# A change to a kernel

A Trainium2 kernel in raw Bass. Each change is traced through the code before it is run; then its result is given, and at the end why.

## The inputs

From the reference program:

~~~python
D_MODEL = 2048
BATCH = 1
SEQ = 256
DEPTH = 1
D_CONV = 512
N_CONV_GROUPS = 4
D_ATT = 1024
N_HEADS = 8
HEAD_DIM = 128
D_CFM = 512
N_CFM_GROUPS = 4
D_MIX = D_CONV + D_ATT + D_CFM
D_IN = 3 * D_CONV + 3 * D_ATT + 2 * D_CFM
SHORT_CONV_W = 3
CFM_CONV_W = 31
MOBA_BLOCK = 256
MOBA_TOPK = 3
Q_CHUNK = 64
N_GROUPS = 4
EXPERTS_PER_GROUP = 8
N_EXPERTS = N_GROUPS * EXPERTS_PER_GROUP
TOPK_IN_GROUP = 2
D_EXPERT = 512
ROW_BLOCK = 128
EPS = 1e-6
NEG = -1e30
kernel_name = 'hymba_parallel_conv_moba_conformer_hmoe'
_drawn_inputs = setup_inputs
def setup_inputs(seed: int = 0) -> dict:
    key = jax.random.key(seed)
    ks = jax.random.split(key, 20)
    L, D = DEPTH, D_MODEL
    def nrm(k, shape, scale):
        return jax.random.normal(k, shape, jnp.float32) * scale
    return {
        'x': nrm(ks[0], (BATCH, SEQ, D), 1.0),
        'norm1_g': 1.0 + nrm(ks[1], (L, D), 0.01),
        'w_in': nrm(ks[2], (L, D, D_IN), D ** -0.5),
        'conv_a_w': nrm(ks[3], (L, SHORT_CONV_W, D_CONV), SHORT_CONV_W ** -0.5),
        'conv_c_w': nrm(ks[4], (L, CFM_CONV_W, D_CFM), CFM_CONV_W ** -0.5),
        'conv_c_b': nrm(ks[5], (L, D_CFM), 0.01),
        'ln_c_g': 1.0 + nrm(ks[6], (L, D_CFM), 0.01),
        'ln_c_b': nrm(ks[7], (L, D_CFM), 0.01),
        'w_out': nrm(ks[8], (L, D_MIX, D), D_MIX ** -0.5),
        'norm2_g': 1.0 + nrm(ks[9], (L, D), 0.01),
        'router_g_w': nrm(ks[10], (L, D, N_GROUPS), D ** -0.5),
        'router_g_b': nrm(ks[11], (L, N_GROUPS), 0.01),
        'router_e_w': nrm(ks[12], (L, D, N_EXPERTS), D ** -0.5),
        'router_e_b': nrm(ks[13], (L, N_EXPERTS), 0.01),
        'w_gate': nrm(ks[14], (L, N_EXPERTS, D, D_EXPERT), D ** -0.5),
        'w_up': nrm(ks[15], (L, N_EXPERTS, D, D_EXPERT), D ** -0.5),
        'w_down': nrm(ks[16], (L, N_EXPERTS, D_EXPERT, D), D_EXPERT ** -0.5),
        'final_g': 1.0 + nrm(ks[17], (D,), 0.01),
    }
def setup_inputs(seed=0):
    import zlib
    import numpy as np
    out = dict(_drawn_inputs(seed))
    spreads = {}
    factors = {'norm1_g': 2.909,
     'conv_c_b': 3.441,
     'ln_c_g': 14.004,
     'ln_c_b': 49.054,
     'norm2_g': 3.218,
     'router_g_b': 8.883,
     'router_e_b': 19.693,
     'final_g': 180.779}
    for name, (base, spread) in spreads.items():
        noise = np.random.default_rng([zlib.crc32(name.encode()), seed]).standard_normal(out[name].shape)
        drawn = base * np.exp(spread * noise) if base else spread * noise
        out[name] = __import__('jax').numpy.asarray(drawn.astype(out[name].dtype))
    for name, factor in factors.items():
        out[name] = (out[name] * factor).astype(out[name].dtype)
    return out
~~~

## The kernel

This version passes the check below. Parts that the changes do not touch are left out, as marked.

~~~python
from contextlib import ExitStack
import concourse.bass as bass
from concourse import mybir
ALU = mybir.AluOpType
ACT = mybir.ActivationFunctionType
AX = mybir.AxisListType
F32 = mybir.dt.float32
F32R = mybir.dt.float32r
I32 = mybir.dt.int32
U32 = mybir.dt.uint32
P = 128
S = 256
T = S // P
D = 2048
C = D // P
NB = 512
# ... lines 17 to 20 left out
GROUPS, PER_GROUP = 4, 8
E = GROUPS * PER_GROUP
SLOTS = 2 * S
OVER = 3
# ... lines 25 to 31 left out
N_FIRST = len(FIRST_BLOCKS)
N_HALVES = N_HEADS // HALF_HEADS
OUT_BLOCK0 = N_FIRST + 3 * N_HALVES
MOE_BLOCK0 = OUT_BLOCK0 + D // NB
# ... lines 36 to 41 left out
def hybrid_moe_program(nc, a, out, y_sorted):
    with ExitStack() as ctx:
        def sb(name, shape, dt=F32):
            return ctx.enter_context(nc.sbuf_tensor(name, shape, dt))
        def sem(name):
            return ctx.enter_context(nc.semaphore(name))
        x_tok = sb("x_tok", [P, T, D])
# ... lines 49 to 53 left out
        ZC = S + TAPS_A - 1
        HCW = S + TAPS_C - 1
        Q0, K0, V0 = 0, HALF_HEADS * S, 2 * HALF_HEADS * S
        CV0 = V0 + T * NB
# ... lines 58 to 62 left out
        zone_u = sb("zone_u", [P, max(Z0 + J * ZC, (C + 1) * SLOTS)])
        def u3(at, a_, b_, pat="p (a b) -> p a b"):
            return zone_u[:, at:at + a_ * b_].rearrange(pat, a=a_)
        hT_hi, hT_lo = (z[:, :].rearrange("p (c s) -> p c s", c=C) for z in (h_hi, h_lo))
        h_tok = u3(0, T, D)
# ... lines 68 to 73 stand in the diff
        sqT = u3(HC0, J, S)
        hcT, zT = u3(HC0, J, HCW), u3(Z0, J, ZC)
        logits, probs = u3(HC0, 2, SOFT), u3(HC0 + 2 * SOFT, 2, SOFT)
        probsT = zone_u[:, HC0 + 4 * SOFT:HC0 + 5 * SOFT]
        x_sorted = u3(0, C, SLOTS)
        x_sorted_pad = zone_u[:, C * SLOTS:C * SLOTS + P]
        win_hi, win_lo = (z[:, 0:C * P].rearrange("p (c n) -> p c n", c=C) for z in (h_hi, h_lo))
# ... lines 81 to 86 stand in the diff
        rstdT = sb("rstdT", [P, S])
# ... lines 88 to 102 stand in the diff
        over = sb("over", [P, 4, E])
        row_of = sb("row_of", [P, E + OVER])
        ramp = sb("ramp", [P, E])
        iota_row = sb("iota_row", [P, SLOTS])
        iota_p = sb("iota_p", [P, 1])
        start_i = sb("start_i", [1, E + OVER + 1], I32)
        over_i = sb("over_i", [1, 2 * OVER], I32)
        row_i = sb("row_i", [P, E + OVER], I32)
        row_now = sb("row_now", [P, 1], I32)
        slot_i = sb("slot_i", [P, 2 * T], I32)
        with ExitStack() as mixers:
            y_hi, y_lo = (mixers.enter_context(nc.sbuf_tensor(n, [P, C * S], F32R)) for n in ("y_hi", "y_lo"))
        y_rows = sb("y_rows", [P, D])
        silu_g = sb("silu_g", [P, NB])
        hidden = sb("hidden", [P, NB])
        final_w = sb("final_w", [P, D])
        yT_hi, yT_lo = (z[:, :].rearrange("p (c s) -> p c s", c=C) for z in (y_hi, y_lo))
        h2_hi, h2_lo = (z[:, :].rearrange("p (t d) -> p t d", t=T) for z in (y_hi, y_lo))
        h2_hi_c, h2_lo_c = (z[:, :].rearrange("p (t k c) -> p t c k", t=T, c=C) for z in (y_hi, y_lo))
        bank = [ctx.enter_context(nc.psum_tensor(f"bank{i}", [P, NB], F32)) for i in range(8)]
        x_loaded = [sem(f"x_loaded{t}") for t in range(T)]
        par_loaded = sem("par_loaded")
        router_loaded = sem("router_loaded")
        w_loaded = [sem(f"w_loaded{m}") for m in range(STAGES)]
        hi_made = sem("hi_made")
        lo_made = sem("lo_made")
# ... lines 129 to 138 stand in the diff
        turned = sem("turned")
        turned_h2 = sem("turned_h2")
        h2_lo_made = sem("h2_lo_made")
# ... lines 142 to 156 left out
        h2_hi_made = sem("h2_hi_made")
# ... lines 158 to 176 left out
        mixed_added = sem("mixed_added")
# ... lines 178 to 188 left out
        tables_ready = sem("tables_ready")
# ... lines 190 to 197 left out
        store_started = sem("store_started")
        rows_free = sem("rows_free")
        fg_loaded = sem("fg_loaded")
# ... lines 201 to 206 stand in the diff
        def col(i, n=1):
            return small[:, i:i + n]
        SS, MS, RT_, RSTD = col(0, 2), col(2, 2), col(4, 2), col(6, 2)
        NMAX, ESUM, ERCP = small[:, 8:12], small[:, 12:16], small[:, 16:20]
        GM, GS, GR, PGRP, KM4 = (col(20 + 2 * i, 2) for i in range(5))
        EM, ES, ER, Q1, Q2, KM8 = (col(30 + 2 * i, 2) for i in range(6))
        GATE1, GATE2, TOP = col(42, 2), col(44, 2), col(46, 2)
        SLOT = small[:, 48:52]
        KOV, NONE = small[:, 52:55], small[:, 55:58]
# ... lines 216 to 218 left out
        CM = C // STAGES
        def chunk(n):
            return n + 1
        def columns(w, c0):
            return [w[:, m * CM:(m + 1) * CM, bass.ds(c0, NB)] for m in range(STAGES)]
# ... lines 224 to 226 left out
        def load(sp, b, chunks):
            for m, src in enumerate(chunks):
                if not (isinstance(b, int) and b == 0):
                    sp.wait_ge(lo_made, chunk(4 * b + (m - 4)))
                dst = stage[m][:, :]
                if len(src.shape) == 3:
                    dst = dst.rearrange("p (c n) -> p c n", c=CM)
                sp.dma_start(dst, src).then_inc(w_loaded[m], 16)
        def split_hi(act, b, br, m):
            act.wait_ge(w_loaded[m], b * 16 + 16)
            if not (isinstance(b, int) and 4 * b + m < PARTS):
                act.wait_ge(used, chunk(4 * b + (m - PARTS)))
            nc.scalar.activation(w_hi[(br + m) % PARTS][:, :], stage[m][:, :], ACT.Copy).then_inc(hi_made, 1)
        def split_lo(dve, b, br, m):
            i = (br + m) % PARTS
            dve.wait_ge(hi_made, chunk(4 * b + m))
            nc.vector.tensor_tensor(w_lo[i][:, :], stage[m][:, :], w_hi[i][:, :].bitcast(F32),
                                    ALU.subtract).then_inc(lo_made, 1)
        def x_sorted_from(first):
            return zone_u[:, bass.ds(first, C * SLOTS)].rearrange("p (c n) -> p c n", c=C)[:, :, 0:P]
        def g_block(e):
            return e * 3 + (MOE_BLOCK0 - 1)
# ... lines 249 to 252 left out
        def _(sp):
            for t in range(T):
                sp.dma_start(x_tok[:, t, :], a["x"][0, t * P:(t + 1) * P, :]).then_inc(x_loaded[t], 16)
            for row, src in ((R_WA, a["conv_a_w"][0]), (R_WC, a["conv_c_w"][0]), (R_CB, a["conv_c_b"]),
                             (R_LG, a["ln_c_g"]), (R_LB, a["ln_c_b"])):
                sp.dma_start(par[row:row + src.shape[0], :], src).then_inc(par_loaded, 16)
            sp.dma_start(g1[:, :], a["norm1_g"][0].rearrange("(p c) -> p c", c=C)).then_inc(par_loaded, 16)
            for n, c0 in enumerate(FIRST_BLOCKS):
                load(sp, n, columns(w_in, c0))
                if n == 0:
# ... lines 263 to 270 stand in the diff
            for b in range(D // NB):
                load(sp, OUT_BLOCK0 + b, columns(w_out, b * NB))
            load(sp, MOE_BLOCK0, expert(0, 0))
            load(sp, MOE_BLOCK0 + 1, expert(1, 0))
            sp.wait_ge(sorted_done, C)
            sp.dma_start(final_w[:, :], a["final_g"].rearrange("(o d) -> o d", o=1).broadcast_to([P, D])).then_inc(fg_loaded, 16)
            with sp.Fori(1, E) as e:
                load(sp, g_block(e), expert(0, e))
                load(sp, g_block(e) + 1, expert(1, e))
                load(sp, g_block(e) + 2, expert(2, e - 1))
            load(sp, g_block(E), expert(2, E - 1))
            sp.wait_ge(tables_ready, 1)
            flag = sp.value_load(over_i[0:1, OVER:OVER + 1], min_val=0, max_val=E)
            with sp.If(flag > 0):
                with sp.Fori(E, E + OVER) as t:
                    e = sp.value_load(over_i[0:1, bass.ds(t - E, 1)], min_val=0, max_val=E - 1)
                    for which in range(3):
                        load(sp, over_block(t) + which, expert(which, e))
            for t in range(T):
                sp.wait_ge(fin_ready, t + 1)
                sp.dma_start(out[t * P:(t + 1) * P, :], x_tok[:, t, :]).then_inc(stored, 16)
            sp.wait_ge(stored, 16 * T)
        @block.gpsimd
        def _(pool):
            step = [0]
            def link(ins):
                step[0] += 1
# ... lines 298 to 303 stand in the diff
                               base=0, pattern=[[-1, P]], channel_multiplier=1).then_inc(consts, 1)
            pool.iota(bias_d[:, 0:P], pattern=[[1, P]], base=0, channel_multiplier=-1,
                      allow_small_or_imprecise_dtypes=True)
# ... lines 307 to 315 left out
            pool.iota(ramp[:, :], pattern=[[-1, E]], base=E, channel_multiplier=0,
                      allow_small_or_imprecise_dtypes=True).then_inc(consts, 1)
            pool.iota(iota_p[:, :], pattern=[[1, 1]], base=0, channel_multiplier=1,
# ... lines 319 to 324 stand in the diff
            def store_rows(t):
                pool.wait_ge(y_act, 2 * t + 4)
                pool.wait_ge(y_dve, 2 * t + 4)
                pool.wait_ge(row_ready, t + 1)
                pool.sem_inc(store_started, 1)
                pool.indirect_dma_start(
                    out=y_sorted, out_offset=bass.IndirectOffsetOnAxis(ap=row_now[:, 0:1], axis=0),
                    in_=y_rows[:, :], in_offset=None, bounds_check=SLOTS - 1, oob_is_err=False).then_inc(y_stored, 16)
                pool.wait_ge(y_stored, 16 * t + 16)
                pool.sem_inc(rows_free, 1)
            pool.wait_ge(tables_ready, 1)
            with pool.Fori(0, E) as e:
                store_rows(e)
            flag = pool.value_load(over_i[0:1, OVER:OVER + 1], min_val=0, max_val=E)
            with pool.If(flag > 0):
                with pool.Fori(E, E + OVER) as t:
                    store_rows(t)
            for t in range(T):
                for k in range(2):
                    pool.indirect_dma_start(
                        out=stage[k * T + t][:, :], out_offset=None, in_=y_sorted,
                        in_offset=bass.IndirectOffsetOnAxis(ap=slot_i[:, k * T + t:k * T + t + 1], axis=0),
                        bounds_check=SLOTS - 1, oob_is_err=True).then_inc(gathered[t], 16)
        @block.scalar
        def _(act):
            step = [0]
            def link(ins):
# ... lines 352 to 357 stand in the diff
            act.wait_ge(mean_sq, 1)
            nc.scalar.activation(RT_, MS, ACT.Sqrt).then_inc(root, 1)
            act.wait_ge(par_loaded, 16 * 6)
# ... lines 361 to 366 left out
            def split_block(b, br, between):
                split_hi(act, b, br, 0)
                split_hi(act, b, br, 1)
                between()
                split_hi(act, b, br, 2)
                split_hi(act, b, br, 3)
            def nothing():
# ... lines 374 to 389 left out
            for j in range(J):
                act.wait_ge(ln_centred, j + 1)
                nc.scalar.activation(sqT[:, j, :], cvT[:, j, :], ACT.Square).then_inc(ln_square, 1)
# ... lines 393 to 395 left out
            with act.Fori(0, N_HALVES) as f:
                b0 = f * 3 + N_FIRST
                def q_out():
                    act.wait_ge(used, chunk(4 * b0 + 3))
                    for j in range(J):
                        nc.scalar.activation(qT[:, j, :], bank[4 + j][:, 0:S], ACT.Copy, scale=float(P) ** -0.5).then_inc(proj_act, 1)
# ... lines 402 to 411 left out
                for h in range(HALF_HEADS):
                    b = h % 2
                    act.wait_ge(neg_max, f * HALF_HEADS + (h + 1))
                    for lo, hi, i in ((0, P, 0), (P, 3 * P, 1)):
                        nc.scalar.activation(probs[:, b, lo:hi], logits[:, b, lo:hi], ACT.Exp,
                                             bias=NMAX[:, 2 * b + i:2 * b + i + 1],
                                             accum_out=ESUM[:, 2 * b + i:2 * b + i + 1]).then_inc(exps, 1)
# ... lines 419 to 423 left out
            for m in range(3):
                split_hi(act, OUT_BLOCK0, OUT_BLOCK0 % 3, m)
            act.wait_ge(ln_eps, 1)
            nc.scalar.activation(rstdT[:, :], rstdT[:, :], ACT.Sqrt).then_inc(ln_root, 1)
            for j in range(J):
                act.wait_ge(ln_scaled, j + 1)
                nc.scalar.activation(cvT[:, j, :], cvT[:, j, :], ACT.Silu, bias=parT[:, j, R_LB:R_LB + 1],
                                     scale=parT[:, j, R_LG:R_LG + 1]).then_inc(ln_out, 1)
            for j in range(J):
# ... lines 433 to 447 stand in the diff
                for i in range(2):
                    nc.scalar.activation(h2T[:, 2 * k + i, :], bank[k % 4][:, i * S:(i + 1) * S], ACT.Copy,
                                         scale=g2[:, 2 * k + i:2 * k + i + 1]).then_inc(turned_act, 1)
            for t in range(T):
                act.wait_ge(h_ready, T + t + 1)
                act.wait_ge(used, chunk(4 * MOE_BLOCK0 - 1))
                nc.scalar.activation(h2_hi[:, t, :], h_tok[:, t, :], ACT.Copy).then_inc(h2_hi_made, 1)
# ... lines 455 to 457 left out
            nc.scalar.activation(r8[:, 1], r8[:, 0], ACT.Exp).then_inc(rt, 1)
# ... lines 459 to 464 left out
            def window(t):
                first = act.value_load(start_i[0:1, bass.ds(t, 1)], min_val=0, max_val=SLOTS)
# ... lines 467 to 469 left out
            def turn_out(t):
                act.wait_ge(hidden_turned, t + 1)
                nc.scalar.activation(hiddenT_hi, bank[2][:, :], ACT.Copy).then_inc(hidden_hi, 1)
            def rows_out(t, down_block):
                act.wait_ge(used, chunk(4 * down_block + 3))
                act.wait_ge(rows_free, t + 1)
# ... lines 476 to 482 stand in the diff
            b = MOE_BLOCK0
            split_hi(act, b, b % 3, 3)
            for m in range(2):
                split_hi(act, b + 1, (b + 1) % 3, m)
            act.wait_ge(used, chunk(4 * b + 3))
            silu_of(0)
            for m in range(2, 4):
                split_hi(act, b + 1, (b + 1) % 3, m)
            act.wait_ge(used, chunk(4 * b + 7))
            window(1)
            def expert_round(e, former_rows):
                b, br = g_block(e), (MOE_BLOCK0 + 2) % 3
                split_hi(act, b, br, 0)
                split_hi(act, b, br, 1)
                if former_rows:
                    rows_out(e - 2, b - 1)
                split_hi(act, b, br, 2)
                split_hi(act, b, br, 3)
                split_hi(act, b + 1, br + 1, 0)
                turn_out(e - 1)
                split_hi(act, b + 1, br + 1, 1)
                split_hi(act, b + 1, br + 1, 2)
                silu_of(e)
                split_hi(act, b + 1, br + 1, 3)
                split_hi(act, b + 2, br + 2, 0)
                split_hi(act, b + 2, br + 2, 1)
                split_hi(act, b + 2, br + 2, 2)
                window(e + 1)
                split_hi(act, b + 2, br + 2, 3)
# ... lines 512 to 524 stand in the diff
                    b, br = over_block(t), OVER_BLOCK0 % 3
                    for m in range(4):
                        split_hi(act, b, br, m)
                    for m in range(3):
                        split_hi(act, b + 1, br + 1, m)
                    silu_of(t)
                    split_hi(act, b + 1, br + 1, 3)
                    split_hi(act, b + 2, br + 2, 0)
                    split_hi(act, b + 2, br + 2, 1)
                    turn_out(t)
                    split_hi(act, b + 2, br + 2, 2)
                    window(t + 1)
# ... lines 537 to 546 stand in the diff
            step = [0]
            def link(ins):
                step[0] += 1
                ins.then_inc(dve_step, 1)
                dve.wait_ge(dve_step, step[0])
            V = nc.vector
            def rstd_of(n):
                dve.wait_ge(sum_sq, 2 * n)
                V.tensor_scalar(MS, SS, 1.0 / D, EPS, ALU.mult, ALU.add).then_inc(mean_sq, 1)
                dve.wait_ge(root, n)
                link(V.reciprocal(RSTD, RT_))
            rstd_of(1)
            for t in range(T):
                V.tensor_scalar(h_tok[:, t, :], x_tok[:, t, :], RSTD[:, t:t + 1], None, ALU.mult).then_inc(h_ready, 1)
# ... lines 561 to 570 left out
            def split_block(b, br, between=None):
                for m in range(4):
                    split_lo(dve, b, br, m)
                    if between is not None:
                        between(m)
            def gated(m):
# ... lines 577 to 583 left out
                for j in range(J):
                    V.tensor_scalar(cvT[:, j, :], hcT[:, j, 0:S], parT[:, j, R_WC:R_WC + 1],
                                    parT[:, j, R_CB:R_CB + 1], ALU.mult, ALU.add).then_inc(conv_tap, 1)
            def taps(first, last):
                with dve.Fori(first, last) as i:
                    for j in range(J):
                        dve.wait_ge(conv_tap, i * J + (j + 1 - J))
                        V.scalar_tensor_tensor(cvT[:, j, :], hcT[:, j, bass.ds(i, S)], parT[:, j, bass.ds(i + R_WC, 1)],
                                               cvT[:, j, :], ALU.mult, ALU.add).then_inc(conv_tap, 1)
# ... lines 593 to 621 left out
            V.engine_nop().then_inc(conv_done, 1)
# ... lines 623 to 627 left out
            for j in range(J):
                V.scalar_tensor_tensor(cvT[:, j, :], bank[4][:, 0:S], -1.0 / NB, cvT[:, j, :], ALU.mult,
                                       ALU.add).then_inc(ln_centred, 1)
            for j in range(J):
                dve.wait_ge(y_hi_made, j + 1)
                V.tensor_tensor(yT_lo[:, j, :], tmpT[:, j, :], yT_hi[:, j, :].bitcast(F32), ALU.subtract).then_inc(ya_ready, 1)
            dve.wait_ge(ln_var, 1)
            V.tensor_scalar(rstdT[:, :], bank[5][:, 0:S], 1.0 / NB, EPS, ALU.mult, ALU.add).then_inc(ln_eps, 1)
            dve.wait_ge(consts, CONSTS)
            with dve.Fori(0, N_HALVES) as f:
# ... lines 638 to 644 left out
                def out_lo(h):
                    dve.wait_ge(y_hi_made, f * HALF_HEADS + (J + h + 1))
                    at = bass.ds(f * HALF_HEADS + (J + h), 1)
                    V.tensor_tensor(yT_lo[:, at, :].rearrange("p a s -> p (a s)"), bank[3][:, 0:S],
                                    yT_hi[:, at, :].bitcast(F32).rearrange("p a s -> p (a s)"),
                                    ALU.subtract).then_inc(att_copied, 1)
# ... lines 651 to 672 left out
            for m in range(3):
                split_lo(dve, OUT_BLOCK0, OUT_BLOCK0 % 3, m)
# ... lines 675 to 678 left out
            for j in range(J):
                dve.wait_ge(y_hi_made, J + N_HEADS + j + 1)
                V.tensor_tensor(yT_lo[:, 3 * J + j, :], cvT[:, j, :], yT_hi[:, 3 * J + j, :].bitcast(F32),
                                ALU.subtract).then_inc(yc_ready, 1)
            split_lo(dve, OUT_BLOCK0, OUT_BLOCK0 % 3, 3)
            def add_mixed(b):
                dve.wait_ge(used, chunk(4 * (OUT_BLOCK0 + b) + 3))
                for t in range(T):
                    at = x_tok[:, t, b * NB:(b + 1) * NB]
                    V.tensor_tensor(at, at, bank[2 * b + t][:, :], ALU.add).then_inc(mixed_added, 1)
# ... lines 689 to 709 stand in the diff
            def spread(v, n):
                return v.unsqueeze(2).broadcast_to([P, T, n])
            link(V.tensor_reduce(GM, lgrp, AX.X, ALU.max))
            V.tensor_tensor(r4[:, 0], lgrp, spread(GM, GROUPS), ALU.subtract).then_inc(rt_in, 1)
            dve.wait_ge(rt, 1)
            link(V.tensor_reduce(GS, r4[:, 1], AX.X, ALU.add))
            link(V.reciprocal(GR, GS))
            link(V.tensor_tensor(r4[:, 1], r4[:, 1], spread(GR, GROUPS), ALU.mult))
            link(V.tensor_reduce(PGRP, r4[:, 1], AX.X, ALU.max))
            def first_max(dst, vals, top, key, km, n):
                link(V.tensor_tensor(key, vals, spread(top, n), ALU.is_equal))
                link(V.tensor_tensor(key, key, ramp[:, E - n:E].unsqueeze(1).broadcast_to([P, T, n]), ALU.mult))
                link(V.tensor_reduce(km, key, AX.X, ALU.max))
                link(V.tensor_tensor(dst, key, spread(km, n), ALU.is_equal))
            first_max(r4[:, 3], r4[:, 1], PGRP, r4[:, 2], KM4, GROUPS)
            for t in range(T):
                link(V.tensor_tensor(r32[:, 0, t, :].rearrange("p (g e) -> p g e", g=GROUPS),
                                     lg[:, t, GROUPS:].rearrange("p (g e) -> p g e", g=GROUPS),
                                     r4[:, 3, t, :].unsqueeze(2).broadcast_to([P, GROUPS, PER_GROUP]), ALU.mult))
                link(V.tensor_reduce(r8[:, 2, t, :], r32[:, 0, t, :].rearrange("p (g e) -> p e g", g=GROUPS), AX.X, ALU.add))
            link(V.tensor_reduce(EM, r8[:, 2], AX.X, ALU.max))
            V.tensor_tensor(r8[:, 0], r8[:, 2], spread(EM, PER_GROUP), ALU.subtract).then_inc(rt_in, 1)
            dve.wait_ge(rt, 2)
            link(V.tensor_reduce(ES, r8[:, 1], AX.X, ALU.add))
            link(V.reciprocal(ER, ES))
            link(V.tensor_tensor(r8[:, 1], r8[:, 1], spread(ER, PER_GROUP), ALU.mult))
            link(V.tensor_reduce(Q1, r8[:, 1], AX.X, ALU.max))
            first_max(r8[:, 3], r8[:, 1], Q1, r8[:, 2], KM8, PER_GROUP)
            link(V.scalar_tensor_tensor(r8[:, 1], r8[:, 3], -2.0, r8[:, 1], ALU.mult, ALU.add))
            link(V.tensor_reduce(Q2, r8[:, 1], AX.X, ALU.max))
            first_max(r8[:, 4], r8[:, 1], Q2, r8[:, 2], KM8, PER_GROUP)
            link(V.tensor_tensor(TOP, Q1, Q2, ALU.add))
# ... lines 742 to 746 left out
            for k in range(2):
                for t in range(T):
                    link(V.tensor_tensor(chosen[:, k, t, :].rearrange("p (g e) -> p g e", g=GROUPS),
# ... lines 750 to 755 stand in the diff
                link(V.tensor_tensor(r32[:, k], chosen[:, k], posv, ALU.mult))
                link(V.tensor_reduce(SLOT[:, k * T:(k + 1) * T], r32[:, k], AX.X, ALU.add))
            dve.wait_ge(consts, CONSTS + 1)
            for t in range(T):
                link(V.tensor_scalar(pick[:, t, :], iota_row[:, :], SLOT[:, t:t + 1], None, ALU.is_equal))
                V.scalar_tensor_tensor(pick[:, t, :], iota_row[:, :], SLOT[:, T + t:T + t + 1], pick[:, t, :].bitcast(F32), ALU.is_equal,
                                       ALU.add).then_inc(pick_ready, 1)
            link(V.tensor_copy(slot_i[:, :], SLOT))
            link(V.memset(starts[:, E + OVER:], 0.0))
# ... lines 765 to 796 stand in the diff
                first = dve.value_load(start_i[0:1, bass.ds(t, 1)], min_val=0, max_val=SLOTS)
                dve.wait_ge(win_hi_made, t + 1)
                V.tensor_tensor(win_lo, x_sorted_from(first), win_hi.bitcast(F32), ALU.subtract).then_inc(win_ready, 1)
# ... lines 800 to 802 left out
            def turn_out(t):
                dve.wait_ge(hidden_hi, t + 1)
                V.tensor_tensor(hiddenT_lo, bank[2][:, :], hiddenT_hi.bitcast(F32), ALU.subtract).then_inc(hiddenT_ready, 1)
            def rows_out(t, down_block):
                dve.wait_ge(used, chunk(4 * down_block + 3))
                dve.wait_ge(rows_free, t + 1)
# ... lines 809 to 819 stand in the diff
            def expert_round(e, former_rows):
                b, br = g_block(e), (MOE_BLOCK0 + 2) % 3
                split_lo(dve, b, br, 0)
                split_lo(dve, b, br, 1)
                if former_rows:
                    rows_out(e - 2, b - 1)
                split_lo(dve, b, br, 2)
                split_lo(dve, b, br, 3)
                split_lo(dve, b + 1, br + 1, 0)
                turn_out(e - 1)
                for m in range(1, 4):
                    split_lo(dve, b + 1, br + 1, m)
                for m in range(3):
                    split_lo(dve, b + 2, br + 2, m)
                window(e + 1)
                hidden_of(e)
                split_lo(dve, b + 2, br + 2, 3)
# ... lines 837 to 847 stand in the diff
            with dve.If(flag > 0):
                with dve.Fori(E, E + OVER) as t:
                    b, br = over_block(t), OVER_BLOCK0 % 3
                    split_block(b, br)
                    split_block(b + 1, br + 1)
                    dve.wait_ge(used, chunk(4 * b + 7))
                    hidden_of(t)
                    split_lo(dve, b + 2, br + 2, 0)
                    split_lo(dve, b + 2, br + 2, 1)
                    turn_out(t)
                    split_lo(dve, b + 2, br + 2, 2)
                    window(t + 1)
                    split_lo(dve, b + 2, br + 2, 3)
                    rows_out(t, b + 2)
            for t in range(T):
                dve.wait_ge(gathered[t], 32)
# ... lines 864 to 876 stand in the diff
        def _(pe):
            M = nc.tensor
            def turn_all(base, even):
                for k in range(C // 2):
# ... lines 881 to 887 left out
                    for i in range(2):
                        for t in range(T):
                            ins = M.transpose(bank[k % 4][:, i * S + t * P:i * S + (t + 1) * P],
                                              h_tok_c[:, t, 2 * k + i, :], ident[:, :])
# ... lines 892 to 897 left out
            pe.wait_ge(h_ready, T)
# ... lines 899 to 908 left out
            def channels(b, br, banks):
                for m in range(STAGES):
                    hi, lo = parts(b, br, m)
# ... lines 912 to 917 left out
            def rows(b, br, banks, left_hi, left_lo, before_chunk=None):
                for m in range(STAGES):
                    if before_chunk is not None:
                        before_chunk(m)
                    hi, lo = parts(b, br, m)
# ... lines 923 to 946 left out
            with pe.Fori(0, N_HALVES) as f:
# ... lines 948 to 952 left out
                def score(h):
                    if h >= 2:
                        pe.wait_ge(neg_max, g + (h - 1))
                    dst = bank[6 + h % 2]
                    M.matmul(dst[:, 0:P], qT[:, h, 0:P], kT[:, h, 0:P], start=True, stop=True)
                    M.matmul(dst[:, P:3 * P], qT[:, h, P:S], kT[:, h, :], start=True, stop=True).then_inc(scores, 1)
# ... lines 959 to 962 left out
                for h in range(HALF_HEADS):
# ... lines 964 to 973 left out
                    M.matmul(bank[3][:, 0:P], v_tok[:, 0, hd], probsT[:, 0:P], start=True, stop=True)
                    M.matmul(bank[3][:, P:S], v_tok[:, 0, hd], probsT[:, P:2 * P], start=True, stop=False)
                    M.matmul(bank[3][:, P:S], v_tok[:, 1, hd], probsT[:, 2 * P:3 * P], start=False, stop=True).then_inc(att_out, 1)
# ... lines 977 to 981 left out
            for i in range(D // NB):
                b = OUT_BLOCK0 + i
                rows(b, b % 3, bank[2 * i:2 * i + 2], yT_hi, yT_lo, yc_there if i == 0 else None)
            pe.wait_ge(mixed_added, 2 * (D // NB))
            pe.wait_ge(h_ready, 2 * T)
# ... lines 987 to 999 stand in the diff
            for t in range(T):
                ins = M.matmul(bank[5][0:E, 0:P], chosen[:, 2, t, :], ones[:, :], start=(t == 0), stop=(t == T - 1))
            ins.then_inc(cnt_done, 1)
            pe.wait_ge(cnt_copied, 1)
            for t in range(T):
                dst = bank[4][:, 128 + t * E:128 + (t + 1) * E]
                M.matmul(dst, before[:, :], chosen[:, 2, t, :], start=True, stop=False)
                for tt in range(t):
                    M.matmul(dst, ones[:, :], chosen[:, 2, tt, :], start=False, stop=False)
                M.matmul(dst, cntT, before[0:E, 0:E], start=False, stop=True)
            M.matmul(bank[4][:, 192:192 + E], cntT, before[0:E, 0:E], start=True, stop=True)
            for t in range(T):
                ins = M.matmul(bank[4][:, 224:224 + E], ones[:, :], chosen[:, 2, t, :], start=(t == 0), stop=(t == T - 1))
            ins.then_inc(pos_done, 1)
            pe.wait_ge(pick_ready, T)
            pe.wait_ge(h2_lo_made, T)
# ... lines 1016 to 1032 left out
            def down(t, b, br):
                pe.wait_ge(hiddenT_ready, t + 1)
                for j in range(J):
                    hi, lo = parts(b, br, j)
# ... lines 1037 to 1059 left out
            pe.wait_ge(tables_ready, 1)
# ... lines 1061 to 1086 left out
~~~

## The check

Each version is built for the chip and then run in the instruction-level simulator with its race detector on. The run must end, and the outputs must be finite and agree with the reference within bounds. A version can fail by a data race, a semaphore race, a deadlock, NaN or inf, wrong values, a read of memory that it has not written, or a refusal by the build. The simulator fills memory that was never written with NaN and refuses most reads of bytes that still belong to an earlier tile.

## Change 1, to the kernel above

~~~diff
--- before.py
+++ after.py
@@ -68,6 +68,8 @@
         h_tok_c = zone_u[:, 0:T * D].rearrange("p (t k c) -> p t c k", t=T, c=C)
         h2T = u3(T * D, C, S)
         par = zone_u[0:N_PAR, T * D:T * D + NB]
+        rg = zone_u[:, T * D + NB:T * D + NB + C * GROUPS]
+        re = zone_u[:, T * D + 2 * NB:T * D + 2 * NB + C * E]
         qT, kT = u3(Q0, HALF_HEADS, S), u3(K0, HALF_HEADS, S)
         v_tok = u3(V0, T, NB)
         cvT, tmpT = u3(CV0, J, S), u3(TMP0, J, S)
@@ -81,6 +83,7 @@
         hiddenT_hi, hiddenT_lo = (z[:, C * P:C * P + NB] for z in (h_hi, h_lo))
         pick = h_hi[:, C * P + NB:C * P + NB + T * SLOTS].rearrange("p (t n) -> p t n", t=T)
         ident = sb("ident", [P, P])
+        warm = sb("warm", [1, 1])
         ones = sb("ones", [P, P])
         before = sb("before", [P, P])
         bias_d = sb("bias_d", [P, 3 * P])
@@ -88,15 +91,16 @@
         parT = sb("parT", [P, J, N_PAR])
         g1 = sb("g1", [P, C])
         g2 = sb("g2", [P, C])
-        rg = sb("rg", [P, C * GROUPS])
-        re = sb("re", [P, C * E])
-        rbias = sb("rbias", [1, GROUPS + E])
+        rw = sb("rw", [P, C, GROUPS + E])
+        rbias = sb("rbias", [GROUPS + E, 1])
         small = sb("small", [P, 64])
         lg = sb("lg", [P, T, GROUPS + E])
         r4 = sb("r4", [P, 4, T, GROUPS])
         r8 = sb("r8", [P, 6, T, PER_GROUP])
+        sq_parts = r8[:, 5, :, 0:D // NB]
         r32 = sb("r32", [P, 4, T, E])
         chosen = sb("chosen", [P, 3, T, E])
+        logitsT = zone_u[0:GROUPS + E, C * SLOTS + 2 * P:C * SLOTS + 2 * P + S]
         cntT = zone_u[0:E, C * SLOTS + P:C * SLOTS + 2 * P]
         starts = sb("starts", [P, E + OVER + 1])
         counts = sb("counts", [P, E + OVER])
@@ -129,10 +133,16 @@
         used = sem("used")
         consts = sem("consts")
         pads = sem("pads")
+        rw_ready = sem("rw_ready")
+        lt_done = sem("lt_done")
+        lt_copied = sem("lt_copied")
+        starts_ready = sem("starts_ready")
         pool_step = sem("pool_step")
         par_turned = sem("par_turned")
         par_ready = sem("par_ready")
         sum_sq = sem("sum_sq")
+        sq_made = sem("sq_made")
+        warm_set = sem("warm_set")
         mean_sq = sem("mean_sq")
         root = sem("root")
         h_ready = sem("h_ready")
@@ -201,6 +211,7 @@
         slot_ready = sem("slot_ready")
         gathered = [sem(f"gathered{t}") for t in range(T)]
         fin_ms = sem("fin_ms")
+        fin_added = sem("fin_added")
         fin_root = sem("fin_root")
         fin_ready = sem("fin_ready")
         stored = sem("stored")
@@ -263,8 +274,8 @@
                     sp.dma_start(g2[:, :], a["norm2_g"][0].rearrange("(p c) -> p c", c=C)).then_inc(router_loaded, 16)
                     sp.dma_start(rg[:, :], a["router_g_w"][0].rearrange("(p c) g -> p (c g)", c=C)).then_inc(router_loaded, 16)
                     sp.dma_start(re[:, :], a["router_e_w"][0].rearrange("(p c) g -> p (c g)", c=C)).then_inc(router_loaded, 16)
-                    sp.dma_start(rbias[:, 0:GROUPS], a["router_g_b"]).then_inc(router_loaded, 16)
-                    sp.dma_start(rbias[:, GROUPS:], a["router_e_b"]).then_inc(router_loaded, 16)
+                    sp.dma_start(rbias[0:GROUPS, :], a["router_g_b"].rearrange("o g -> g o")).then_inc(router_loaded, 16)
+                    sp.dma_start(rbias[GROUPS:, :], a["router_e_b"].rearrange("o g -> g o")).then_inc(router_loaded, 16)
             with sp.Fori(0, N_HALVES) as f:
                 for m, c0 in enumerate((COL_Q, COL_K, COL_V)):
                     load(sp, f * 3 + (N_FIRST + m), columns(w_in, f * NB + c0))
@@ -298,6 +309,7 @@
                 ins.then_inc(pool_step, 1)
                 pool.wait_ge(pool_step, step[0])
             pool.sem_inc(rows_free, 1)
+            pool.memset(warm[:, :], 1.0).then_inc(warm_set, 1)
             pool.memset(ones[:, :], 1.0).then_inc(consts, 1)
             link(pool.memset(ident[:, :], 0.0))
             pool.affine_select(out=ident[:, :], in_=ident[:, :], compare_op=ALU.not_equal, fill=1.0,
@@ -319,6 +331,10 @@
                       allow_small_or_imprecise_dtypes=True).then_inc(consts, 1)
             pool.iota(iota_row[:, :], pattern=[[1, SLOTS]], base=0, channel_multiplier=0,
                       allow_small_or_imprecise_dtypes=True).then_inc(consts, 1)
+            pool.wait_ge(router_loaded, 16 * 5)
+            pool.tensor_copy(rw[:, :, 0:GROUPS], rg.rearrange("p (c g) -> p c g", c=C)).then_inc(rw_ready, 1)
+            pool.tensor_copy(rw[:, :, GROUPS:], re.rearrange("p (c g) -> p c g", c=C)).then_inc(rw_ready, 1)
+            pool.wait_ge(rw_ready, 2)
             pool.wait_ge(turned, C // 2)
             pool.memset(zT[:, :, 0:TAPS_A - 1], 0.0).then_inc(pads, 1)
             pool.memset(hcT[:, :, 0:TAPS_C - 1], 0.0).then_inc(pads, 1)
@@ -352,6 +368,9 @@
                 step[0] += 1
                 ins.then_inc(act_step, 1)
                 act.wait_ge(act_step, step[0])
+            act.wait_ge(warm_set, 1)
+            nc.scalar.activation(warm[:, :], warm[:, :], ACT.Sqrt).then_inc(warm_set, 1)
+            act.wait_ge(warm_set, 2)
             for t in range(T):
                 act.wait_ge(x_loaded[t], 16)
                 nc.scalar.activation(h_tok[:, t, :], x_tok[:, t, :], ACT.Square, accum_out=SS[:, t:t + 1]).then_inc(sum_sq, 1)
@@ -433,15 +452,20 @@
                 act.wait_ge(ln_out, j + 1)
                 nc.scalar.activation(yT_hi[:, 3 * J + j, :], cvT[:, j, :], ACT.Copy).then_inc(y_hi_made, 1)
             split_hi(act, OUT_BLOCK0, OUT_BLOCK0 % 3, 3)
-            for b in range(OUT_BLOCK0 + 1, MOE_BLOCK0):
-                split_block(b, b % 3, nothing)
+            nc.scalar.activation(warm[:, :], warm[:, :], ACT.Sqrt)
+            def squares(b):
+                for t in range(T):
+                    act.wait_ge(mixed_added, 2 * b + t + 1)
+                    nc.scalar.activation(zone_u[:, (2 * b + t) * NB:(2 * b + t + 1) * NB], x_tok[:, t, b * NB:(b + 1) * NB],
+                                         ACT.Square, accum_out=sq_parts[:, t, b:b + 1]).then_inc(sq_made, 1)
+            for b in range(1, D // NB):
+                split_block(OUT_BLOCK0 + b, (OUT_BLOCK0 + b) % 3, (lambda: squares(b - 2)) if b > 1 else nothing)
+            for b in range(D // NB - 2, D // NB):
+                squares(b)
+            act.wait_ge(mean_sq, 2)
+            nc.scalar.activation(RT_, MS, ACT.Sqrt).then_inc(root, 1)
             for m in range(PARTS):
                 split_hi(act, MOE_BLOCK0, MOE_BLOCK0 % 3, m)
-            for t in range(T):
-                act.wait_ge(mixed_added, 2 * (D // NB) - T + t + 1)
-                nc.scalar.activation(zone_u[:, t * D:(t + 1) * D], x_tok[:, t, :], ACT.Square, accum_out=SS[:, t:t + 1]).then_inc(sum_sq, 1)
-            act.wait_ge(mean_sq, 2)
-            nc.scalar.activation(RT_, MS, ACT.Sqrt).then_inc(root, 1)
             act.wait_ge(router_loaded, 16 * 5)
             for k in range(1, C // 2, 2):
                 act.wait_ge(turned, C // 2 + k + 1)
@@ -476,7 +500,7 @@
                 for i in range(2):
                     nc.scalar.activation(y_rows[:, i * NB:(i + 1) * NB], bank[4 + i][:, :], ACT.Copy).then_inc(y_act, 1)
             act.sem_inc(y_act, 2)
-            act.wait_ge(tables_ready, 1)
+            act.wait_ge(starts_ready, 1)
             act.wait_ge(sorted_dve, C // 2)
             act.wait_ge(sorted_act, C // 2)
             window(0)
@@ -512,13 +536,14 @@
             expert_round(1, False)
             with act.Fori(2, E) as e:
                 expert_round(e, True)
+            split_hi(act, g_block(E), g_block(E) % 3, 0)
+            turn_out(E - 1)
             rows_out(E - 2, g_block(E) - 1)
-            for m in range(2):
-                split_hi(act, g_block(E), g_block(E) % 3, m)
-            turn_out(E - 1)
-            for m in range(2, 4):
+            for m in range(1, 4):
                 split_hi(act, g_block(E), g_block(E) % 3, m)
             rows_out(E - 1, g_block(E))
+            nc.scalar.activation(warm[:, :], warm[:, :], ACT.Sqrt)
+            act.wait_ge(tables_ready, 1)
             flag = act.value_load(over_i[0:1, OVER:OVER + 1], min_val=0, max_val=E)
             with act.If(flag > 0):
                 with act.Fori(E, E + OVER) as t:
@@ -537,10 +562,10 @@
                     split_hi(act, b + 2, br + 2, 3)
                     rows_out(t, b + 2)
             for t in range(T):
-                act.wait_ge(fin_ms, 2 * t + 1)
+                act.wait_ge(fin_added, t + 1)
                 nc.scalar.activation(zone_u[:, t * D:(t + 1) * D], x_tok[:, t, :], ACT.Square,
                                      accum_out=SS[:, t:t + 1]).then_inc(fin_root, 1)
-                act.wait_ge(fin_ms, 2 * t + 2)
+                act.wait_ge(fin_ms, t + 1)
                 nc.scalar.activation(RT_[:, t:t + 1], MS[:, t:t + 1], ACT.Sqrt).then_inc(fin_root, 1)
         @block.vector
         def _(dve):
@@ -689,21 +714,21 @@
             for b in range(1, D // NB):
                 split_block(OUT_BLOCK0 + b, (OUT_BLOCK0 + b) % 3, lambda m: add_mixed(b - 1) if m == 1 else None)
             add_mixed(D // NB - 1)
+            dve.wait_ge(sq_made, 2 * (D // NB))
+            V.tensor_reduce(SS, sq_parts, AX.X, ALU.add).then_inc(sum_sq, T)
+            rstd_of(2)
+            for t in range(T):
+                V.tensor_scalar(h_tok[:, t, :], x_tok[:, t, :], RSTD[:, t:t + 1], None, ALU.mult).then_inc(h_ready, 1)
             for m in range(PARTS):
                 split_lo(dve, MOE_BLOCK0, MOE_BLOCK0 % 3, m)
-            rstd_of(2)
-            for t in range(T):
-                V.tensor_scalar(h_tok[:, t, :], x_tok[:, t, :], RSTD[:, t:t + 1], None, ALU.mult).then_inc(h_ready, 1)
             dve.wait_ge(router_loaded, 16 * 5)
             for k in range(0, C // 2, 2):
                 dve.wait_ge(turned, C // 2 + k + 1)
                 for i in range(2):
                     V.tensor_scalar(h2T[:, 2 * k + i, :], bank[k % 4][:, i * S:(i + 1) * S],
                                     g2[:, 2 * k + i:2 * k + i + 1], None, ALU.mult).then_inc(turned_h2, 1)
-            for t in range(T):
-                dve.wait_ge(h2_hi_made, t + 1)
-                V.tensor_tensor(h2_lo[:, t, :], h_tok[:, t, :], h2_hi[:, t, :].bitcast(F32),
-                                ALU.subtract).then_inc(h2_lo_made, 1)
+            dve.wait_ge(lt_done, 1)
+            V.tensor_scalar(logitsT, bank[5][0:GROUPS + E, 0:S], rbias[:, 0:1], None, ALU.add).then_inc(lt_copied, 1)
             dve.wait_ge(routed, 1)
             link(V.tensor_copy(lg[:, :, :], bank[4][:, 0:T * (GROUPS + E)].rearrange("p (t n) -> p t n", t=T)))
             lgrp = lg[:, :, 0:GROUPS]
@@ -750,6 +775,10 @@
                                          r4[:, 3, t, :].unsqueeze(2).broadcast_to([P, GROUPS, PER_GROUP]),
                                          r8[:, 3 + k, t, :].unsqueeze(1).broadcast_to([P, GROUPS, PER_GROUP]), ALU.mult))
             V.tensor_tensor(chosen[:, 2], chosen[:, 0], chosen[:, 1], ALU.add).then_inc(chosen_ready, 1)
+            for t in range(T):
+                dve.wait_ge(h2_hi_made, t + 1)
+                V.tensor_tensor(h2_lo[:, t, :], h_tok[:, t, :], h2_hi[:, t, :].bitcast(F32),
+                                ALU.subtract).then_inc(h2_lo_made, 1)
             dve.wait_ge(pos_done, 1)
             posv = bank[4][:, 128:128 + T * E].rearrange("p (t e) -> p t e", t=T)
             for k in range(2):
@@ -765,32 +794,10 @@
             link(V.tensor_copy(starts[:, 0:E], bank[4][:, 192:192 + E]))
             link(V.tensor_copy(counts[:, 0:E], bank[4][:, 224:224 + E]))
             V.memset(x_sorted_pad, 0.0)
+            V.tensor_copy(start_i[:, 0:E], starts[0:1, 0:E]).then_inc(starts_ready, 1)
             for c in range(0, C, 2):
                 dve.wait_ge(sorted_done, c + 1)
                 V.tensor_scalar(x_sorted[:, c, :], bank[c % 4][:, :], g2[:, c:c + 1], None, ALU.mult).then_inc(sorted_dve, 1)
-            link(V.tensor_scalar(over[:, 0, :], counts[:, 0:E], float(P), None, ALU.is_gt))
-            link(V.tensor_tensor(over[:, 0, :], over[:, 0, :], ramp[:, :], ALU.mult))
-            link(V.tensor_scalar(over[:, 3, :], starts[:, 0:E], float(P), None, ALU.add))
-            for i in range(OVER):
-                link(V.tensor_reduce(KOV[:, i:i + 1], over[:, 0, :], AX.X, ALU.max))
-                link(V.tensor_scalar(over[:, 1, :], ramp[:, :], KOV[:, i:i + 1], None, ALU.is_equal))
-                link(V.tensor_tensor(over[:, 2, :], over[:, 1, :], over[:, 3, :], ALU.mult))
-                link(V.tensor_reduce(starts[:, E + i:E + i + 1], over[:, 2, :], AX.X, ALU.add))
-                link(V.tensor_tensor(over[:, 2, :], over[:, 1, :], counts[:, 0:E], ALU.mult))
-                link(V.tensor_reduce(counts[:, E + i:E + i + 1], over[:, 2, :], AX.X, ALU.add))
-                link(V.scalar_tensor_tensor(over[:, 0, :], over[:, 0, :], KOV[:, i:i + 1], over[:, 0, :],
-                                            ALU.is_lt, ALU.mult))
-            link(V.tensor_scalar(counts[:, E:], counts[:, E:], -float(P), None, ALU.add))
-            link(V.tensor_scalar(row_of[:, :], counts[:, :], iota_p[:, 0:1], float(4 * SLOTS), ALU.is_le, ALU.mult))
-            link(V.tensor_tensor(row_of[:, :], row_of[:, :], starts[:, 0:E + OVER], ALU.add))
-            link(V.tensor_scalar(row_of[:, :], row_of[:, :], iota_p[:, 0:1], None, ALU.add))
-            link(V.tensor_copy(row_i[:, :], row_of[:, :]))
-            link(V.tensor_copy(start_i[:, :], starts[0:1, :]))
-            link(V.tensor_scalar(NONE, KOV, -1.0, float(E), ALU.mult, ALU.add))
-            link(V.tensor_scalar(NONE, NONE, float(E - 1), None, ALU.min))
-            link(V.tensor_copy(over_i[:, 0:OVER], NONE[0:1, :]))
-            link(V.tensor_copy(over_i[:, OVER:2 * OVER], KOV[0:1, :]))
-            V.engine_nop().then_inc(tables_ready, 1)
             dve.wait_ge(sorted_act, C // 2)
             dve.wait_ge(sorted_dve, C // 2)
             def window(t):
@@ -809,11 +816,36 @@
                 V.tensor_copy(row_now[:, :], row_i[:, bass.ds(t, 1)]).then_inc(row_ready, 1)
                 for i in range(2, 4):
                     V.tensor_copy(y_rows[:, i * NB:(i + 1) * NB], bank[4 + i][:, :]).then_inc(y_dve, 1)
+            def make_tables():
+                link(V.tensor_scalar(over[:, 0, :], counts[:, 0:E], float(P), None, ALU.is_gt))
+                link(V.tensor_tensor(over[:, 0, :], over[:, 0, :], ramp[:, :], ALU.mult))
+                link(V.tensor_scalar(over[:, 3, :], starts[:, 0:E], float(P), None, ALU.add))
+                for i in range(OVER):
+                    link(V.tensor_reduce(KOV[:, i:i + 1], over[:, 0, :], AX.X, ALU.max))
+                    link(V.tensor_scalar(over[:, 1, :], ramp[:, :], KOV[:, i:i + 1], None, ALU.is_equal))
+                    link(V.tensor_tensor(over[:, 2, :], over[:, 1, :], over[:, 3, :], ALU.mult))
+                    link(V.tensor_reduce(starts[:, E + i:E + i + 1], over[:, 2, :], AX.X, ALU.add))
+                    link(V.tensor_tensor(over[:, 2, :], over[:, 1, :], counts[:, 0:E], ALU.mult))
+                    link(V.tensor_reduce(counts[:, E + i:E + i + 1], over[:, 2, :], AX.X, ALU.add))
+                    link(V.scalar_tensor_tensor(over[:, 0, :], over[:, 0, :], KOV[:, i:i + 1], over[:, 0, :],
+                                                ALU.is_lt, ALU.mult))
+                link(V.tensor_scalar(counts[:, E:], counts[:, E:], -float(P), None, ALU.add))
+                link(V.tensor_scalar(row_of[:, :], counts[:, :], iota_p[:, 0:1], float(4 * SLOTS), ALU.is_le, ALU.mult))
+                link(V.tensor_tensor(row_of[:, :], row_of[:, :], starts[:, 0:E + OVER], ALU.add))
+                link(V.tensor_scalar(row_of[:, :], row_of[:, :], iota_p[:, 0:1], None, ALU.add))
+                link(V.tensor_copy(row_i[:, :], row_of[:, :]))
+                V.tensor_copy(start_i[:, E:], starts[0:1, E:])
+                link(V.tensor_scalar(NONE, KOV, -1.0, float(E), ALU.mult, ALU.add))
+                link(V.tensor_scalar(NONE, NONE, float(E - 1), None, ALU.min))
+                link(V.tensor_copy(over_i[:, 0:OVER], NONE[0:1, :]))
+                link(V.tensor_copy(over_i[:, OVER:2 * OVER], KOV[0:1, :]))
+                V.engine_nop().then_inc(tables_ready, 1)
             dve.sem_inc(y_dve, 2)
             window(0)
             b = MOE_BLOCK0
             split_lo(dve, b, b % 3, 3)
             split_block(b + 1, (b + 1) % 3)
+            make_tables()
             dve.wait_ge(used, chunk(4 * b + 7))
             hidden_of(0)
             window(1)
@@ -837,11 +869,10 @@
             expert_round(1, False)
             with dve.Fori(2, E) as e:
                 expert_round(e, True)
+            split_lo(dve, g_block(E), g_block(E) % 3, 0)
+            turn_out(E - 1)
             rows_out(E - 2, g_block(E) - 1)
-            for m in range(2):
-                split_lo(dve, g_block(E), g_block(E) % 3, m)
-            turn_out(E - 1)
-            for m in range(2, 4):
+            for m in range(1, 4):
                 split_lo(dve, g_block(E), g_block(E) % 3, m)
             rows_out(E - 1, g_block(E))
             flag = dve.value_load(over_i[0:1, OVER:OVER + 1], min_val=0, max_val=E)
@@ -864,13 +895,13 @@
                 link(V.scalar_tensor_tensor(x_tok[:, t, :], stage[t][:, :], GATE1[:, t:t + 1],
                                             x_tok[:, t, :], ALU.mult, ALU.add))
                 V.scalar_tensor_tensor(x_tok[:, t, :], stage[T + t][:, :], GATE2[:, t:t + 1],
-                                       x_tok[:, t, :], ALU.mult, ALU.add).then_inc(fin_ms, 1)
+                                       x_tok[:, t, :], ALU.mult, ALU.add).then_inc(fin_added, 1)
+            dve.wait_ge(fg_loaded, 16)
+            for t in range(T):
                 dve.wait_ge(fin_root, 2 * t + 1)
                 V.tensor_scalar(MS[:, t:t + 1], SS[:, t:t + 1], 1.0 / D, EPS, ALU.mult, ALU.add).then_inc(fin_ms, 1)
                 dve.wait_ge(fin_root, 2 * t + 2)
                 link(V.reciprocal(RSTD[:, t:t + 1], RT_[:, t:t + 1]))
-                if t == 0:
-                    dve.wait_ge(fg_loaded, 16)
                 V.scalar_tensor_tensor(x_tok[:, t, :], x_tok[:, t, :], RSTD[:, t:t + 1], final_w[:, :],
                                        ALU.mult, ALU.mult).then_inc(fin_ready, 1)
         @block.tensor
@@ -987,13 +1018,14 @@
             turn_all(C // 2, turned_h2)
             pe.wait_ge(turned_h2, C // 2)
             pe.wait_ge(turned_act, C // 2 + C // 2)
+            pe.wait_ge(rw_ready, 2)
             W = GROUPS + E
-            for t in range(T):
-                for lo, n, w in ((0, GROUPS, rg), (GROUPS, E, re)):
-                    dst = bank[4][:, t * W + lo:t * W + lo + n]
-                    for c in range(C):
-                        M.matmul(dst, h2T[:, c, t * P:(t + 1) * P], w[:, c * n:(c + 1) * n], start=(c == 0), stop=False)
-                    ins = M.matmul(dst, ones[0:1, :], rbias[:, lo:lo + n], start=False, stop=True)
+            for c in range(C):
+                ins = M.matmul(bank[5][0:W, 0:S], rw[:, c, :], h2T[:, c, :], start=(c == 0), stop=(c == C - 1))
+            ins.then_inc(lt_done, 1)
+            pe.wait_ge(lt_copied, 1)
+            for t in range(T):
+                ins = M.transpose(bank[4][:, t * W:(t + 1) * W], logitsT[:, t * P:(t + 1) * P], ident[0:W, 0:W])
             ins.then_inc(routed, 1)
             pe.wait_ge(chosen_ready, 1)
             pe.wait_ge(consts, CONSTS)
~~~

### Trace

1. The hunks, in order.
- `rg`, `re` become views of `zone_u` at columns 4608..4671 and 5120..5631.
- `warm` [1,1] is new. `rw` [P,16,36] is new, `rbias` becomes [36,1], `sq_parts` is `r8[:,5,:,0:4]`, and `logitsT` is `zone_u[0:36, 8448:8704]`.
- New semaphores: `rw_ready`, `lt_done`, `lt_copied`, `starts_ready`, `sq_made`, `warm_set`, `fin_added`.
- SP loads the biases as columns. Pool sets `warm` and packs `rw`.
- ACT adds warm Sqrts, per-block `squares`, and an earlier root. It waits `starts_ready` before windows and `tables_ready` before `flag`, and the tail is reordered.
- DVE reduces the partial squares, makes `h_tok` earlier, copies `logitsT`, delays `h2_lo`, moves the tables into `make_tables`, and reorders the tail and the final norm.
- PE forms transposed logits in bank 5 and transposes them into bank 4.

2. Space and extents. `rw` takes 576*4 = 2304 bytes, exactly what `rg` (256) plus `re` (2048) gave up. `zone_u` has at least 17*512 = 8704 columns, and `logitsT` ends at 8192+256+256 = 8704. The pad holds 8192..8319 and `cntT` holds 8320..8447, so nothing overlaps. `h2T` ends at 4096+4096 = 8192. The extents close.

3. Who else uses the `rg`/`re` bytes? Before them, `h_tok` ends at 4096 and `par` ends at 4608. The DMAs raise `router_loaded` to 16*5 = 80 (g2, rg, re and two biases), and Pool waits for 80 before both copies. Pool then waits `rw_ready` 2, then `turned`, and only then raises `pads`. A writer that waits `pads` is therefore behind these reads. `TMP0` and `HC0` are left out, as are the first projection writes and their waits. With `cvT` ending at 3072+1024 = 4096, `tmpT` or `hcT` may cover these columns. Whether every such writer is behind `pads` is not printed, so this stays a residual risk and not a finding.

4. `warm`. Pool raises `warm_set` to 1; ACT waits 1, raises it to 2 and waits 2. The second Sqrt carries no increment and the third one reads its result. The Trainium skill's PSUM page calls the ScalarE queue strict FIFO, but its VectorE page warns that adjacency alone does not make a read safe. Here thousands of ACT instructions stand between them. Increments such as `sq_made` and `hi_made` from later ACT work are waited by DVE, and ACT then waits on DVE's and PE's results many times. The value stays sqrt(1) = 1.

5. `squares`. The lambda runs inside `split_block`, so `b` is current: b=1 does nothing, b=2 runs `squares(0)`, b=3 runs `squares(1)`, and the later loop runs 2 and 3. The waits on `mixed_added` are 1,2; 3,4; 5,6; 7,8. DVE supplies them in the same t order: `add_mixed(0)` inside the split of OUT+1, (1) in OUT+2, (2) in OUT+3, and (3) after. Could this cycle? `squares(1)` sits after hi chunks 0,1 of OUT+3. `add_mixed(1)` needs only PE's OUT+1 and lo chunks 0,1 of OUT+2, all supplied. `squares(2)` comes after all hi chunks of OUT+3. No cycle.

6. The scratch of `squares` is columns (2b+t)*512, from 0 to 4095, over qT, kT, v_tok and cvT. The first write waits `mixed_added` 1, which follows PE's last chunk of the first out block. That is after the attention matmuls, and after the `yc_ready` reads of `cvT`, which DVE issues before `add_mixed`. It closes.

7. The sum. DVE waits `sq_made` 8 and reduces [P,2,4] to `SS` [P,2], with `then_inc(sum_sq, T)`: 2+2 = 4, the value `rstd_of(2)` waits for. The Trainium skill states compute semaphores step by 1, and this engine instruction steps by 2. The printed code has `sem_inc(y_act, 2)`, but that is a sequencer operation, so it does not settle the case. Arithmetically nothing waits for 3, so no threshold is skipped. A refusal by the build is possible but not shown. `mean_sq` reaches 2, ACT waits for it right after `squares(3)`, and `root` reaches 2.

8. `h_tok` overwrites the scratch after `sq_made` 8, so that is ordered. DVE waits `root` before `split_lo` of MOE, and ACT raises `root` before `split_hi` of MOE, so the two sides agree. `r8[:,5]` is not touched by the printed router steps, which use 0..4 and come later.

9. Logits. `lhsT` is `rw[:,c,:]` [128,36], `rhs` is [128,256], and the output is bank 5 partitions 0..35, 256 columns, within one bank. Start at c=0 and stop at c=15. The last user of bank 5 was `add_mixed(2)` at t=1, covered by `mixed_added` 8. DVE adds `rbias[:,0:1]`, a per-partition scalar on the same 36 partitions; both bias DMAs are within `router_loaded` 80. The group and expert order (0..3, 4..35) matches `rw`. The transpose of [36,128] with `ident[0:36,0:36]` gives [128,36] at bank 4 columns t*36, the layout DVE copies into `lg`. The count matmuls in bank 5 follow `chosen_ready`. Closed.

10. Delayed `h2_lo`. PE waits `h2_lo_made` T after `pick_ready` T; DVE makes `h2_lo` first, then the picks. DVE's wait for `pos_done` needs only the counts, so there is no cycle. `h_tok` must survive until then: ACT's and DVE's `x_sorted` writes follow `sorted_done`, behind `h2_lo_made`. Closed.

11. `starts_ready`. `starts` is written through `link`, then `start_i[:,0:E]` is copied. DVE's own `window(0)` load follows `dve.wait_ge(sorted_dve, C // 2)`, raised by later instructions of that in-order queue. ACT's windows 0, 1 and 2 read static entries below 32, while `make_tables` writes 32..35. `window(32)` at e=31 reads entry 32. By then ACT has waited on `used` values that need `lo_made` chunks made after `make_tables`. `row_i` is linked before any `rows_out`. SP, Pool, PE and now ACT wait `tables_ready` before `over_i`. Closed.

12. Tail. Does `turn_out(E-1)` before `rows_out(E-2)` overwrite `hiddenT` while down of E-2 reads it? `turn_out` waits `hidden_turned` 32. PE's placement of that transpose is left out. If it follows the round's last down block, in-order matmul completion, which the TensorE page states, covers the reads. ACT and DVE are moved alike, and `rows_out(E-2)` needs only `used` of the finished down block and `rows_free`. The printed lines form no cycle.

13. Final norm. `fin_added` goes 1,2. ACT runs square 0 (`fin_root` 1), waits `fin_ms` 1, root 0 (2), square 1 (3), waits `fin_ms` 2, root 1 (4). DVE waits 1,2,3,4 and raises `fin_ms` 1,2. The in-place scaling of `x_tok` follows the square's read. `fg_loaded` comes before both uses. Closed.

14. Weighing. No printed line yields a certain fault. The riskiest new access is Pool's read of `rg`/`re` in shared `zone_u`; the line placed to close it is `pool.wait_ge(rw_ready, 2)` ahead of the `pads` increments, effective if the unseen projection writers wait `pads`. If they do not, a data race would come first. Next come the step of 2 on `sum_sq` and the unseen PE tail. The forecast is a pass.

Verdict before the run: it passes the check (chance of passing: 69 in 100).

### Result

The version passed the check.

## Why change 1 passed

A near version failed with a data race:

~~~text
RaceCondition: Single-core race (core 0)
WRITE(zone_u) without proper synchronization with prior op READ(zone_u) which is Pool instruction #20, but this WRITE is only synchronized with Pool instructions through #14.
Prior Instruction I-509 :  PL TensorCopy out=[dt.float32@rw_set+4:[[576, 128], [36, 16], [1, 32]]] in=[dt.float32@zone_u_set+5120:[[8704, 128], [1, 512]]]  update:S[rw_ready]++1
Current Instruction I-512 :  PL Memset out=[dt.float32@zone_u_set+5120:[[8704, 128], [286, 4], [1, 30]]] mode=Const constant=0  update:S[pads]++1
~~~

From that version to this one:

~~~diff
--- before.py
+++ after.py
@@ -98,4 +98,5 @@
         r4 = sb("r4", [P, 4, T, GROUPS])
         r8 = sb("r8", [P, 6, T, PER_GROUP])
+        sq_parts = r8[:, 5, :, 0:D // NB]
         r32 = sb("r32", [P, 4, T, E])
         chosen = sb("chosen", [P, 3, T, E])
@@ -215,5 +216,4 @@
         fin_ready = sem("fin_ready")
         stored = sem("stored")
-        sq_parts = sb("sq_parts", [P, T, D // NB])
         def col(i, n=1):
             return small[:, i:i + n]
@@ -335,4 +335,5 @@
             pool.tensor_copy(rw[:, :, 0:GROUPS], rg.rearrange("p (c g) -> p c g", c=C)).then_inc(rw_ready, 1)
             pool.tensor_copy(rw[:, :, GROUPS:], re.rearrange("p (c g) -> p c g", c=C)).then_inc(rw_ready, 1)
+            pool.wait_ge(rw_ready, 2)
             pool.wait_ge(turned, C // 2)
             pool.memset(zT[:, :, 0:TAPS_A - 1], 0.0).then_inc(pads, 1)
@@ -715,5 +716,5 @@
             add_mixed(D // NB - 1)
             dve.wait_ge(sq_made, 2 * (D // NB))
-            V.tensor_reduce(SS, sq_parts[:, :, :], AX.X, ALU.add).then_inc(sum_sq, T)
+            V.tensor_reduce(SS, sq_parts, AX.X, ALU.add).then_inc(sum_sq, T)
             rstd_of(2)
             for t in range(T):
~~~

The easiest place to break is the new storage of the router weights. `re` is now `zone_u` columns 5120..5631, and Pool itself soon clears part of that space: `pool.memset(hcT[:, :, 0:TAPS_C - 1], 0.0)`.

The message gives that write as 5120, `[286, 4]`, `[1, 30]`. Its first two rows, 5120..5149 and 5406..5435, fall inside the 512 columns that the `re` copy reads. In the near version nothing on Pool waited for that copy, so the checker found the memset synchronised only through Pool instruction #14, while the read was #20.

Here `pool.wait_ge(rw_ready, 2)` stands between the two copies and the memset. Each copy adds 1, so the value 2 means both have completed. The deciding rule comes from the message: the checker takes program order on Pool as no synchronisation. `pool.wait_ge(turned, C // 2)` covers PE's work and did not cover these copies.

The other moved work is also ordered: `sq_made` reaches 8 before the reduce, `sum_sq` goes 2+2 = 4, and `lt_done` and `lt_copied` order the logits. `starts_ready` covers the early windows. The near diff also moves `sq_parts`, which the message does not involve.

On a chip. No chip run of this version is shown, and a pass in the simulator leaves that open.

The trace in hindsight. The forecast was right. Step 3 decided it, but only partly: it found the right buffer and wait, yet looked for the overwriter among left-out projection writers instead of Pool's own printed `hcT` memset. HC0 is left out; the message puts `hcT` at 5120.

Step 14 is false in "effective if the unseen projection writers wait `pads`": the wait already orders that memset, whatever those writers do. Step 4 overstates in "thousands of ACT instructions": leaving waits aside, 31 expert rounds with at most 15 printed activations each give under 500, and with the other printed work and the left-out lines the activations are in the hundreds.

Steps 3, 10 and 12 lean on left-out lines. The pass settles, for the build and simulator, the step of 2 on `sum_sq`, the unseen `zone_u` writers and the reordered tail.

To carry over. When operands move into a shared buffer, check the next write to those bytes even on the engine that reads them, and find the completion wait between the two; this checker does not accept Pool program order in its place.
